# A change to a kernel

A Trainium2 kernel in raw Bass. Each change is traced through the code before it is run; then its result is given, and at the end why.

## The inputs

From the reference program:

~~~python
D_MODEL = 1024
BATCH = 1
SEQ = 2048
DEPTH = 2
HEAD_DIM = 64
SB_HEADS = 6
RET_HEADS = 6
MEM_HEADS = 4
MEM_TOKENS = 256
SB_WIDTH = SB_HEADS * HEAD_DIM
RET_WIDTH = RET_HEADS * HEAD_DIM
MEM_WIDTH = MEM_HEADS * HEAD_DIM
MIX_WIDTH = SB_WIDTH + RET_WIDTH + MEM_WIDTH
IN_WIDTH = 4 * SB_WIDTH + 4 * RET_WIDTH + 2 * MEM_WIDTH
Q_BLOCK = 128
RET_CHUNK = 128
ROPE_BASE = 10000.0
EPS = 1e-6
kernel_name = "hybrid_stickbreaking_retention_memory"
_drawn_inputs = setup_inputs
def setup_inputs(seed: int = 0) -> dict:
    key = jax.random.key(seed)
    ks = jax.random.split(key, 12)
    f32 = jnp.float32
    x = jax.random.normal(ks[0], (BATCH, SEQ, D_MODEL), f32)
    mem = jax.random.normal(ks[1], (BATCH, MEM_TOKENS, D_MODEL), f32)
    offsets = jax.random.randint(ks[2], (BATCH, 1), 0, 1024, dtype=jnp.int32)
    positions = (jnp.arange(SEQ, dtype=jnp.int32)[None, :] + offsets).astype(jnp.int32)
    norm_g = 1.0 + 0.02 * jax.random.normal(ks[3], (DEPTH, D_MODEL), f32)
    w_in = jax.random.normal(ks[4], (DEPTH, D_MODEL, IN_WIDTH), f32) * D_MODEL ** -0.5
    w_out = jax.random.normal(ks[5], (DEPTH, MIX_WIDTH, D_MODEL), f32) * MIX_WIDTH ** -0.5
    mem_norm_g = 1.0 + 0.02 * jax.random.normal(ks[6], (DEPTH, D_MODEL), f32)
    w_mem_kv = jax.random.normal(ks[7], (DEPTH, D_MODEL, 2 * MEM_WIDTH), f32) * D_MODEL ** -0.5
    mem_q_norm_g = 1.0 + 0.02 * jax.random.normal(ks[8], (DEPTH, HEAD_DIM), f32)
    mem_k_norm_g = 1.0 + 0.02 * jax.random.normal(ks[9], (DEPTH, HEAD_DIM), f32)
    ret_norm_g = 1.0 + 0.02 * jax.random.normal(ks[10], (DEPTH, RET_WIDTH), f32)
    return {"x": x, "mem": mem, "positions": positions, "norm_g": norm_g, "w_in": w_in,
            "w_out": w_out, "mem_norm_g": mem_norm_g, "w_mem_kv": w_mem_kv,
            "mem_q_norm_g": mem_q_norm_g, "mem_k_norm_g": mem_k_norm_g, "ret_norm_g": ret_norm_g}
def setup_inputs(seed=0):
    import zlib
    import numpy as np
    out = dict(_drawn_inputs(seed))
    spreads = {}
    factors = {'mem_norm_g': 8.0, 'mem_q_norm_g': 8.0, 'mem_k_norm_g': 8.0, 'ret_norm_g': 5.699}
    for name, (base, spread) in spreads.items():
        noise = np.random.default_rng([zlib.crc32(name.encode()), seed]).standard_normal(out[name].shape)
        drawn = base * np.exp(spread * noise) if base else spread * noise
        out[name] = __import__('jax').numpy.asarray(drawn.astype(out[name].dtype))
    for name, factor in factors.items():
        out[name] = (out[name] * factor).astype(out[name].dtype)
    return out
~~~

## The kernel

This version passes the check below. Parts that the changes do not touch are left out, as marked.

~~~python
from contextlib import ExitStack
import numpy as np
import concourse.bass as bass
from concourse import mybir
F32 = mybir.dt.float32
F32R = mybir.dt.float32r
BF16 = mybir.dt.bfloat16
I32 = mybir.dt.int32
ALU = mybir.AluOpType
ACT = mybir.ActivationFunctionType
AX = mybir.AxisListType
P = 128
D_MODEL = 1024
SEQ = 2048
DEPTH = 2
HD = 64
SB_HEADS, RET_HEADS, MEM_HEADS = 6, 6, 4
MEM_TOKENS = 256
IN_WIDTH = (4 * SB_HEADS + 4 * RET_HEADS + 2 * MEM_HEADS) * HD
# ... lines 20 to 22 left out
TILES = SEQ // P
SPAN = 512
SPANS = SEQ // SPAN
NBLK = IN_WIDTH // P
SBP, RETP, MEMP = SB_HEADS // 2, RET_HEADS // 2, MEM_HEADS // 2
# ... lines 28 to 31 left out
SBV = len(ORDER)
ORDER += range(_SB + 2 * SBP, _SB + 3 * SBP)
RETV = len(ORDER)
# ... lines 35 to 51 left out
def constants():
# ... lines 53 to 59 left out
    for h in range(RET_HEADS):
        c[:, C_DEC + h * P:C_DEC + (h + 1) * P] = np.where(gap >= 0, np.exp(lg[h] * np.maximum(gap, 0)), 0) * HD ** -0.5
        c[:, C_KD + h] = np.exp(lg[h] * (P - 1 - i)) * HD ** -0.5
        rows = slice((h % 2) * HD, (h % 2 + 1) * HD)
        c[rows, C_QD + h // 2 * P:C_QD + (h // 2 + 1) * P] = np.exp(lg[h] * (i + 1))[None, :]
        c[rows, C_CD + h // 2] = np.exp(lg[h] * P)
# ... lines 66 to 70 left out
def build(nc, x, mem, positions, norm_g, w_in, w_out, mem_norm_g, w_mem_kv, mem_q_norm_g, mem_k_norm_g,
          ret_norm_g, consts, out):
    proj = nc.dram_tensor("proj", (NBLK * P, SEQ), F32, kind="Internal").ap()
# ... lines 74 to 88 left out
class Phase:
# ... lines 90 to 99 left out
    def sem(self, name):
        s = self.stack.enter_context(self.nc.semaphore(f"{self.name}_{name}"))
        self.sems.append(s)
        return s
# ... lines 104 to 112 left out
def prologue(nc, cst, x_in, x_run, mem, positions, mem_norm_g, w_mem_kv, gq, gk, consts, rotary, mem_k, mem_v):
# ... lines 114 to 117 left out
    with Phase(nc, "pro") as ph:
# ... lines 119 to 140 left out
        cst_in, pos_in, mem_in, g_in, qk_in = (ph.sem(n) for n in ("cst_in", "pos_in", "mem_in", "g_in", "qk_in"))
        w_loaded = [ph.sem(f"w_loaded{l}") for l in range(DEPTH)]
        x_copied, stored = ph.sem("x_copied"), ph.sem("stored")
        table_ready, table_stored = ph.sem("table_ready"), ph.sem("table_stored")
        sq_ready, root_ready, turned, kv_ready, k_turned = (
            ph.sem(n) for n in ("sq_ready", "root_ready", "turned", "kv_ready", "k_turned"))
        dve, act = ph.sem("dve"), ph.sem("act")
        var_ready, rows_ready, cols_ready, kn_ready, out_ready, ang_ready = (
            ph.sem(n) for n in ("var_ready", "rows_ready", "cols_ready", "kn_ready", "out_ready", "ang_ready"))
# ... lines 150 to 175 left out
        def _(pool):
            pool.wait_ge(mem_in, 16)
            for i in range(4):
                rows = slice(i * SEQ // 4, (i + 1) * SEQ // 4)
                pool.dma_start(x_run[rows, :], x_in[rows, :]).then_inc(x_copied, 16)
# ... lines 181 to 295 left out
def project(nc, cst, layer, x_run, norm_g, w_in, rotary, proj, proj_lo):
    XR = 4
    PAIRS = NBLK // 2
    with Phase(nc, "prj") as ph:
# ... lines 300 to 306 left out
        var, y, t, lv = (ph.sb(n, [P, TILES]) for n in ("var", "y", "t", "lv"))
# ... lines 308 to 314 left out
        x_loaded = [ph.sem(f"x_loaded{i}") for i in range(XR)]
        w_loaded = [ph.sem(f"w_loaded{i}") for i in range(2)]
        g_loaded, table_loaded = ph.sem("g_loaded"), ph.sem("table_loaded")
        stored = [ph.sem(f"stored{c}") for c in range(SPANS)]
        lo_stored = [ph.sem(f"lo_stored{c}") for c in range(SPANS)]
        squared, var_ready, log_ready, root_ready, dve, x_scaled = (
            ph.sem(n) for n in ("squared", "var_ready", "log_ready", "root_ready", "dve", "x_scaled"))
        x_turned, hg_ready, hi_ready, lo_ready = (ph.sem(n) for n in ("x_turned", "hg_ready", "hi_ready", "lo_ready"))
        whi_ready, wlo_ready, acc_ready, evacuated, copied, sig_ready, rotated = (
            ph.sem(n) for n in ("whi_ready", "wlo_ready", "acc_ready", "evacuated", "copied", "sig_ready", "rotated"))
# ... lines 325 to 342 left out
        def _(sp):
# ... lines 344 to 349 left out
            def store(kind, n, c, at):
                if c == 0 and 2 <= n + 1 < NBLK:
                    load_w(n + 1)
                cols = slice(c * SPAN, (c + 1) * SPAN)
                if kind == "rotate":
                    sp.wait_ge(rotated, at - SPANS * RETQ + 1)
                else:
                    sp.wait_ge(evacuated, at + 1)
                sp.dma_start(proj[n * P:(n + 1) * P, cols], stage[:, c, :]).then_inc(stored[c], 16)
                if kind == "split":
                    sp.dma_start(proj_lo[n * P:(n + 1) * P, cols], extra[:, c, :]).then_inc(lo_stored[c], 16)
            sp.dma_start(g_c[:, :], norm_g[bass.ds(layer, 1)].rearrange("o (c p) -> (o p) c", p=P),
                         allow_slow_non_contiguous=True).then_inc(g_loaded, 16)
            for i in range(TILES):
# ... lines 364 to 368 left out
            sp.wait_ge(x_turned, TILES)
            for i in range(2):
                sp.dma_start(table[:, i, :], rotary[i * P:(i + 1) * P, :]).then_inc(table_loaded, 16)
            for kind, n0, n1 in KINDS:
                for pair in range(n0 // 2, n1 // 2):
                    for slot, c, at, _ in parts(pair):
                        store(kind, 2 * pair + slot, c, at)
# ... lines 376 to 379 left out
        def _(act):
            def w_split(pair, slot):
# ... lines 382 to 384 left out
                elif not (isinstance(pair, int) and pair == 0):
# ... lines 386 to 408 left out
            for i in range(TILES + 3):
                if i < TILES:
# ... lines 411 to 414 left out
                if 0 <= i - 1 < TILES:
# ... lines 416 to 420 left out
                if 0 <= i - 3 < TILES:
# ... lines 422 to 428 left out
        def _(pool):
            def w_split(pair, slot):
# ... lines 431 to 434 left out
                elif not (isinstance(pair, int) and pair == 0):
# ... lines 436 to 446 left out
            for j in range(TILES):
# ... lines 448 to 454 left out
        def _(v):
# ... lines 456 to 460 left out
            def evacuate(kind, n, c, at, a):
# ... lines 462 to 467 left out
                elif kind == "rotate":
                    cols = slice(c * SPAN, (c + 1) * SPAN)
# ... lines 470 to 473 left out
                    nc.vector.tensor_tensor(to, a[:, :], table[:, 0, cols], ALU.mult)
                    for q in range(4):
                        src, dst = slice((q ^ 1) * 32, (q ^ 1) * 32 + 32), slice(q * 32, q * 32 + 32)
                        ins = nc.vector.tensor_tensor(extra[dst, c, :], a[src, :], table[src, 1, cols], ALU.mult)
                    ins.then_inc(evacuated, 1)
                elif kind == "plain":
                    v.wait_ge(acc_ready, at + 1)
                    v.wait_ge(stored[c], n * 16)
                    nc.vector.tensor_copy(to, a[:, :]).then_inc(evacuated, 1)
                else:
                    v.wait_ge(sig_ready, (n - GATE0) * SPANS + c + 1)
                    nc.vector.tensor_tensor(to, a[:, :], to, ALU.mult).then_inc(evacuated, 1)
            def blocks(pair, kind, last):
                for slot, c, at, bank in parts(pair):
                    evacuate(kind, 2 * pair + slot, c, at, ps_a[bank])
            v.wait_ge(g_loaded, 16)
            for i in range(TILES + 2):
                if i < TILES:
                    v.wait_ge(squared, i + 1)
                    nc.vector.tensor_scalar(var[:, i:i + 1], var[:, i:i + 1], 1.0 / D_MODEL, EPS, ALU.mult, ALU.add).then_inc(var_ready, 1)
                if 0 <= i - 1 < TILES:
                    j = i - 1
                    v.wait_ge(root_ready, j + 1)
                    v.wait_ge(var_ready, j + 1)
                    s = slice(j, j + 1)
                    step(nc.vector.tensor_tensor(t[:, s], y[:, s], y[:, s], ALU.mult))
                    step(nc.vector.scalar_tensor_tensor(t[:, s], t[:, s], -0.5, var[:, s], ALU.mult, ALU.mult))
                    step(nc.vector.scalar_tensor_tensor(y[:, s], t[:, s], 1.5, y[:, s], ALU.add, ALU.mult))
                    nc.vector.tensor_scalar(x_t[:, j % XR, :], x_t[:, j % XR, :], y[:, s], None, ALU.mult).then_inc(x_scaled, 1)
                if 0 <= i - 2 < TILES:
                    j = i - 2
                    v.wait_ge(x_turned, j + 1)
                    if j >= 2:
                        v.wait_ge(lo_ready, j - 1)
                    nc.vector.tensor_tensor(hg[:, j % 2, :, :], ps_t[j % 2][:, :, :], wide(g_c[:, :], P), ALU.mult).then_inc(hg_ready, 1)
            by_pairs(v, blocks)
        @block.tensor
        def _(pe):
            def turn(j):
                pe.wait_ge(x_scaled, j + 1)
                if j >= 2:
                    pe.wait_ge(hg_ready, j - 1)
                for k in range(KC):
                    mm = nc.tensor.transpose(ps_t[j % 2][:, k, :], x_t[:, j % XR, k * P:(k + 1) * P], cst[:, C_ID:C_ID + P])
                mm.then_inc(x_turned, 1)
            def matmuls(slot, c, a):
                for k in range(KC):
                    for i, (w, h) in enumerate(((w_hi, h_hi), (w_hi, h_lo), (w_lo, h_hi))):
                        mm = nc.tensor.matmul(a[:, :], w[:, slot, k, :], h[:, k, c * SPAN:(c + 1) * SPAN],
                                              start=k == 0 and i == 0, stop=k == KC - 1 and i == 2)
                mm.then_inc(acc_ready, 1)
            TURNS = ((6, 7), (8, 9), (10, 11), (12, 13, 14, 15), (), (), (), ())
            for j in range(6):
                turn(j)
            pe.wait_ge(whi_ready, 2)
            pe.wait_ge(wlo_ready, 2)
            for slot, c, at, bank in parts(0):
                if slot == 0:
                    pe.wait_ge(hi_ready, 4 * c + 4)
                    pe.wait_ge(lo_ready, 4 * c + 4)
                if at >= SPANS:
                    pe.wait_ge(evacuated, at - SPANS + 1)
                matmuls(slot, c, ps_a[bank])
                for j in TURNS[at]:
                    turn(j)
            with pe.Fori(1, PAIRS) as pair:
                for slot in range(2):
                    pe.wait_ge(whi_ready, 2 * pair + slot + 1)
                    pe.wait_ge(wlo_ready, 2 * pair + slot + 1)
                    for c in range(SPANS):
                        pe.wait_ge(evacuated, (2 * pair + slot - 1) * SPANS + c + 1)
                        matmuls(slot, c, ps_a[c])
class Unit:
    def __init__(self, n, t, h, lo, width, first, last):
        self.n, self.t, self.h, self.lo, self.width, self.first, self.last = n, t, h, lo, width, first, last
        self.row = t * SB_HEADS + h
def units():
    found = []
    for t in range(TILES):
        count = -(-(t + 1) * P // SPAN)
        cuts = [(t + 1) * u // count * P for u in range(count + 1)]
        for h in range(SB_HEADS):
            for u in range(count - 1, -1, -1):
                found.append(Unit(len(found), t, h, cuts[u], cuts[u + 1] - cuts[u], u == count - 1, u == 0))
    return found
# ... lines 559 to 565 stand in the diff
        n = first[t + 1] - first[t]
        for k, what in enumerate(SIDE):
            if what:
                side.setdefault(first[t] + k * n // len(SIDE), []).append((what, t + 1 if what == "turn_v" else t))
    B, W3 = 4, 3
    SIG, SCAN, WEIGH, TURN, SPLIT, PV, FOLD = range(1, 8)
    STEPS = len(U) + FOLD
    def at(n, stage):
        return (n - stage,) if 0 <= n - stage < len(U) else ()
    with Phase(nc, "mix") as ph:
        k_st = ph.sb("k_st", [P, SB_HEADS, SEQ], F32R)
        v_st = ph.sb("v_st", [P, TILES, SB_HEADS, 2, HD], F32R)
        v_in = ph.sb("v_in", [P, 2, SBP, P])
        r_in = ph.sb("r_in", [P, 2, 3 * RETP, P])
        q_hi = ph.sb("q_hi", [P, 2, SB_HEADS, P], F32R)
        q_lo = ph.sb("q_lo", [P, 2, SB_HEADS, P], F32R)
        eye = ph.sb("eye", [P, P], BF16)
        mask = ph.sb("mask", [P, P], BF16)
        beta = ph.sb("beta", [P, B, SPAN])
        keep = ph.sb("keep", [P, B, SPAN])
        stick = ph.sb("stick", [P, B, SPAN + 1])
        zero = ph.sb("zero", [P, SPAN])
        w_t = ph.sb("w_t", [P, W3, SPAN])
        wt = ph.sb("wt", [P, W3, SPAN // P, 2, P], F32R)
        f1 = ph.sb("f1", [HD, 2, 2 * P])
        f2 = ph.sb("f2", [P, 2, 2 * P])
        o_t = ph.sb("o_t", [P, 2, MIXP, P])
        q_bd = ph.sb("q_bd", [P, 2, RETP, 2 * P])
        q_dec = ph.sb("q_dec", [P, RETP, P])
        k_hat = ph.sb("k_hat", [P, RETP * P])
        r_v = ph.sb("r_v", [P, RETP * P])
        sc = ph.sb("sc", [P, RET_HEADS, P])
        state = ph.sb("state", [P, RETP, P])
        ps_z = [ph.ps(f"ps_z{i}", [P, SPAN]) for i in range(2)]
        ps_w = [ph.ps(f"ps_w{i}", [P, SPAN]) for i in range(2)]
        ps_o = [ph.ps(f"ps_o{i}", [P, 512]) for i in range(2)]
        ps_1 = ph.ps("ps_1", [P, 512])
        ps_2 = ph.ps("ps_2", [P, 512])
        names = ("consts_ready z_ready sig_ready scanned seeded weighted w_turned wt_hi wt_lo pv_ready folded1 folded2 "
                 "folded zeroed qdec_ready "
                 "v_turned v_hi v_lo k_turned rv_turned khat_ready rv_ready scores1_ready scores2_ready sc_ready out_ready "
                 "ret_copied kv_ready "
                 "state_decayed state_ready").split()
        s = {n: ph.sem(n) for n in names}
        (consts_ready, z_ready, sig_ready, scanned, seeded, weighted, w_turned, wt_hi, wt_lo, pv_ready, folded1, folded2,
         folded, zeroed, qdec_ready,
         v_turned, v_hi, v_lo, k_turned, rv_turned, khat_ready, rv_ready, scores1_ready, scores2_ready, sc_ready, out_ready,
         ret_copied, kv_ready,
         state_decayed, state_ready) = (s[n] for n in names)
        sb_loaded = [ph.sem(f"sb_loaded{i}") for i in range(2)]
        ret_loaded = [ph.sem(f"ret_loaded{i}") for i in range(2)]
        o_stored = [ph.sem(f"o_stored{i}") for i in range(2)]
        v_loaded = [ph.sem(f"v_loaded{i}") for i in range(2)]
        SB_DMAS, RET_DMAS = 6, 4
        block = ph.block()
        @block.sync
        def _(sp):
            his = proj[0:RETQ * P, :].rearrange("(h d) n -> d h n", d=HD)
            los = proj_lo.rearrange("(h d) n -> d h n", d=HD)
            values = proj[SBV * P:RETV * P, :].rearrange("(b p) n -> p b n", p=P)
            ret_qk = proj[RETQ * P:SBV * P, :].rearrange("(b p) n -> p b n", p=P)
# ... lines 627 to 664 stand in the diff
        def _(pe):
            def turn_v(t):
                if t >= TILES:
                    return
                pe.wait_ge(v_loaded[t % 2], 16 * (t // 2 + 1))
                if t == 1:
                    pe.wait_ge(v_lo, 1)
                if t >= 2:
                    pe.wait_ge(ret_copied, t - 1)
                for p in range(SBP):
                    mm = nc.tensor.transpose(ps_1[:, p * P:(p + 1) * P], v_in[:, t % 2, p, :], cst[:, C_ID:C_ID + P])
                mm.then_inc(v_turned, 1)
            def turn_k(t):
                pe.wait_ge(ret_loaded[t % 2], 16 * RET_DMAS * (t // 2 + 1))
                pe.wait_ge(v_lo, min(t + 2, TILES))
                pe.wait_ge(v_hi, min(t + 2, TILES))
                if t == TILES - 1:
                    pe.wait_ge(ret_copied, t)
                for p in range(RETP):
                    mm = nc.tensor.transpose(ps_1[:, p * P:(p + 1) * P], r_in[:, t % 2, RETP + p, :], cst[:, C_ID:C_ID + P])
                mm.then_inc(k_turned, 1)
            def turn_rv(t):
                if t >= 1:
                    pe.wait_ge(state_ready, t)
                for p in range(RETP):
                    mm = nc.tensor.transpose(ps_2[:, p * P:(p + 1) * P], r_in[:, t % 2, 2 * RETP + p, :], cst[:, C_ID:C_ID + P])
                mm.then_inc(rv_turned, 1)
            def scores1(t):
                pe.wait_ge(khat_ready, t + 1)
                for p in range(2):
                    mm = nc.tensor.matmul(ps_1[:, p * 2 * P:(p + 1) * 2 * P], r_in[:, t % 2, RETP + p, :], q_bd[:, t % 2, p, :],
                                          start=True, stop=True)
                mm.then_inc(scores1_ready, 1)
            def scores2(t):
                pe.wait_ge(rv_ready, t + 1)
                nc.tensor.matmul(ps_2[:, 0:2 * P], r_in[:, t % 2, RETP + 2, :], q_bd[:, t % 2, 2, :],
                                 start=True, stop=True).then_inc(scores2_ready, 1)
            def ret_out(p):
                def out(t):
                    pe.wait_ge(sc_ready, 2 * t + 2)
                    pe.wait_ge(qdec_ready, t + 1)
                    cols = slice(p * P, (p + 1) * P)
                    if t:
                        nc.tensor.matmul(ps_1[:, cols], state[:, p, :], q_dec[:, p, :], start=True, stop=False, skip_group_check=True)
                    for i in range(2):
                        rows = slice(i * HD, (i + 1) * HD)
                        mm = nc.tensor.matmul(ps_1[rows, cols], r_v[:, p * P + i * HD:p * P + (i + 1) * HD], sc[:, 2 * p + i, :],
                                              start=not t, stop=True, skip_group_check=True)
                    if p == RETP - 1:
                        mm.then_inc(out_ready, 1)
                return out
            def kv(t):
                for p in range(RETP):
                    cols = slice(p * P, (p + 1) * P)
                    mm = nc.tensor.matmul(ps_2[:, cols], k_hat[:, cols], r_v[:, cols], start=True, stop=True)
                mm.then_inc(kv_ready, 1)
            jobs = {"turn_v": turn_v, "turn_k": turn_k, "turn_rv": turn_rv, "scores1": scores1, "scores2": scores2,
                    "out0": ret_out(0), "out1": ret_out(1), "out2": ret_out(2), "kv": kv}
            pe.wait_ge(consts_ready, 4)
            turn_v(0)
            for n in range(STEPS):
                for m in at(n, TURN):
                    pe.wait_ge(weighted, m + 1)
                    if m >= 2:
                        pe.wait_ge(wt_lo, m - 1)
                    for b in range(U[m].width // P):
                        mm = nc.tensor.transpose(ps_w[m % 2][:, b * P:(b + 1) * P], w_t[:, m % W3, b * P:(b + 1) * P], cst[:, C_ID:C_ID + P])
                    mm.then_inc(w_turned, 1)
                for m in at(n, 0):
                    u = U[m]
                    if m == first[u.t]:
                        pe.wait_ge(sb_loaded[u.t % 2], 16 * SB_DMAS * (u.t // 2 + 1))
                    if m >= 2:
                        pe.wait_ge(sig_ready, m - 1)
                    z, keys = ps_z[m % 2][:, 0:u.width], k_st[:, u.h, u.lo:u.lo + u.width]
                    nc.tensor.matmul(z, q_hi[:, u.t % 2, u.h, :], keys, start=True, stop=False)
                    mm = nc.tensor.matmul(z, q_lo[:, u.t % 2, u.h, :], keys, start=False, stop=not u.first)
                    if u.first:
                        mm = nc.tensor.matmul(ps_z[m % 2][:, u.width - P:u.width], eye[:, :], mask[:, :], start=False, stop=True)
                    mm.then_inc(z_ready, 1)
                for m in at(n, PV):
                    u = U[m]
                    pe.wait_ge(wt_lo, m + 1)
                    if u.first and u.h == 0:
                        pe.wait_ge(v_hi, u.t + 1)
                        pe.wait_ge(v_lo, u.t + 1)
                    if u.first and u.row >= 2:
                        pe.wait_ge(folded2, u.row - 1)
                    for b in range(u.width // P):
                        mm = nc.tensor.matmul(ps_o[u.row % 2][:, 0:2 * P],
                                              v_st[:, u.lo // P + b, u.h, :, :].rearrange("p a d -> p (a d)"),
                                              wt[:, m % W3, b, :, :].rearrange("p a q -> p (a q)"),
                                              start=u.first and b == 0, stop=u.last and b == u.width // P - 1)
                    mm.then_inc(pv_ready, 1)
                for what, t in side.get(n, ()):
                    jobs[what](t)
        @block.scalar
        def _(act):
            def turn_v(t):
                if t >= TILES:
                    return
                act.wait_ge(v_turned, t + 1)
                nc.scalar.copy(v_st[:, t, :, 0, :], ps_1[:, 0:SBP * P].rearrange("p (h d) -> p h d", d=HD)).then_inc(v_hi, 1)
            def copy_rv(t):
                act.wait_ge(rv_turned, t + 1)
                if t:
                    act.wait_ge(kv_ready, t)
                nc.scalar.copy(r_v[:, :], ps_2[:, 0:RETP * P]).then_inc(rv_ready, 1)
            def ret_out(t):
                act.wait_ge(out_ready, t + 1)
                if t >= 2:
                    act.wait_ge(o_stored[t % 2], 16 * (t // 2))
                nc.scalar.copy(o_t[:, t % 2, SBP:MIXP, :], ps_1[:, 0:RETP * P].rearrange("p (b n) -> p b n", n=P)).then_inc(ret_copied, 1)
            jobs = {"turn_v": turn_v, "turn_rv": copy_rv, "out2": ret_out}
            turn_v(0)
            for n in range(STEPS + 1):
                for m in at(n, SPLIT):
                    act.wait_ge(w_turned, m + 1)
                    if m >= W3:
                        act.wait_ge(pv_ready, m - W3 + 1)
                    blocks = U[m].width // P
                    nc.scalar.copy(wt[:, m % W3, 0:blocks, 0, :], ps_w[m % 2][:, 0:U[m].width].rearrange("p (b n) -> p b n", n=P)).then_inc(wt_hi, 1)
                for m in at(n, FOLD):
                    if U[m].last:
                        r = U[m].row
                        act.wait_ge(pv_ready, m + 1)
                        if r >= 2:
                            act.wait_ge(folded2, r - 1)
                        nc.scalar.copy(f1[:, r % 2, :], ps_o[r % 2][HD:P, 0:2 * P]).then_inc(folded1, 1)
                for m in at(n, SIG):
                    act.wait_ge(z_ready, m + 1)
                    if m >= B:
                        act.wait_ge(weighted, m - B + 1)
                        act.wait_ge(scanned, m - B + 1)
                    z = ps_z[m % 2][:, 0:U[m].width]
                    nc.scalar.activation(keep[:, m % B, 0:U[m].width], z, ACT.Sigmoid, scale=-HD ** -0.5)
                    nc.scalar.activation(beta[:, m % B, 0:U[m].width], z, ACT.Sigmoid, scale=HD ** -0.5).then_inc(sig_ready, 1)
                for what, t in side.get(n - 1, ()):
                    if what in jobs:
                        jobs[what](t)
        @block.vector
        def _(v):
            def turn_v(t):
                if t >= TILES:
                    return
                v.wait_ge(v_hi, t + 1)
                nc.vector.tensor_tensor(v_st[:, t, :, 1, :], ps_1[:, 0:SBP * P].rearrange("p (h d) -> p h d", d=HD),
                                        v_st[:, t, :, 0, :], ALU.subtract).then_inc(v_lo, 1)
            def decay_k(t):
                v.wait_ge(k_turned, t + 1)
                if t:
                    v.wait_ge(kv_ready, t)
                nc.vector.tensor_tensor(k_hat[:, :].rearrange("p (h d) -> p h d", d=HD),
                                        ps_1[:, 0:RETP * P].rearrange("p (h d) -> p h d", d=HD),
                                        wide(cst[:, C_KD:C_KD + RET_HEADS], HD), ALU.mult).then_inc(khat_ready, 1)
# ... lines 820 to 830 left out
            def add_state(t):
                v.wait_ge(kv_ready, t + 1)
                v.wait_ge(state_decayed, t + 1)
                for i in range(2):
                    rows, cols = slice(i * HD, (i + 1) * HD), slice(i * HD, (i + 1) * HD)
                    ins = nc.vector.tensor_tensor(state[rows, :, cols], ps_2[rows, 0:RETP * P].rearrange("p (b n) -> p b n", n=P)[:, :, cols],
                                                  state[rows, :, cols], ALU.add)
                ins.then_inc(state_ready, 1)
            jobs = {"turn_v": turn_v, "turn_k": decay_k, "scores1": decay_scores1, "scores2": decay_scores2, "kv": add_state}
# ... lines 840 to 844 left out
            turn_v(0)
            for n in range(STEPS + 1):
# ... lines 847 to 872 left out
                for m in at(n, FOLD):
                    if U[m].last:
# ... lines 875 to 879 left out
                        rows = slice((u.h % 2) * HD, (u.h % 2 + 1) * HD)
                        nc.vector.tensor_tensor(f2[rows, pair % 2, :], ps_o[r % 2][0:HD, 0:2 * P], f1[:, r % 2, :], ALU.add).then_inc(folded2, 1)
        @block.gpsimd
        def _(pool):
            def decay_q(t):
                pool.wait_ge(ret_loaded[t % 2], 16 * RET_DMAS * (t // 2 + 1))
# ... lines 886 to 894 left out
            jobs = {"turn_k": decay_q, "out2": decay_state}
# ... lines 896 to 916 left out
def emit(nc, cst, layer, proj, mixed, mem_k, mem_v, ret_norm_g, w_out, x_run):
    MT = MEM_TOKENS // P
    R, XR = 4, 3
    NR = RETP * P
    NVAR = NR + MEM_HEADS
    with Phase(nc, "emt") as ph:
# ... lines 923 to 951 left out
        s = {n: ph.sem(n) for n in names}
# ... lines 953 to 955 left out
        w_loaded = [ph.sem(f"w_loaded{c}") for c in range(ALLP)]
        loaded = [ph.sem(f"loaded{i}") for i in range(R)]
        x_loaded = [ph.sem(f"x_loaded{i}") for i in range(XR)]
        stored = [ph.sem(f"stored{i}") for i in range(XR)]
        DMAS = 3
        block = ph.block()
        STEPS = range(-2, TILES)
        W_STEPS = (range(ALLP // 2), range(ALLP // 2, ALLP))
        def here(t):
            return 0 <= t < TILES
        @block.sync
        def _(sp):
# ... lines 968 to 971 left out
            def load(t):
                at, cols = t % R, slice(t * P, (t + 1) * P)
                if t >= R:
                    sp.wait_ge(split_lo, t - R + 1)
                sp.dma_start(m[:, at, 0:MIXP, :], mix_v[:, :, cols]).then_inc(loaded[at], 16)
                sp.dma_start(m[:, at, MIXP:ALLP, :], mem_q[:, :, cols]).then_inc(loaded[at], 16)
                sp.dma_start(g[:, at, :, :], gates[:, :, cols]).then_inc(loaded[at], 16)
# ... lines 979 to 982 left out
            load(0)
# ... lines 984 to 987 left out
            for t in range(1, R):
# ... lines 989 to 991 left out
                load(t)
            load_x(0)
            for t in range(TILES + 1):
                if here(t + R):
                    load(t + R)
# ... lines 997 to 1001 left out
            for i in range(XR):
                sp.wait_ge(stored[i], 16 * len(range(i, TILES, XR)))
# ... lines 1004 to 1057 left out
        def _(v):
# ... lines 1059 to 1098 left out
            def add(t, half):
# ... lines 1100 to 1102 left out
                cols = slice(half * 512, (half + 1) * 512)
                nc.vector.tensor_tensor(x_t[:, t % XR, cols], ps_y[2 * (t % 2) + half][:, :], x_t[:, t % XR, cols], ALU.add).then_inc(added, 1)
# ... lines 1105 to 1107 left out
            for i in range(2):
                rows = slice(i * HD, (i + 1) * HD)
                nc.vector.tensor_copy(kb_raw[rows, :, i, :], k_raw[rows, :, :]).then_inc(kb_ready, 1)
# ... lines 1111 to 1133 left out
            add(TILES - 1, 1)
# ... lines 1135 to 1159 left out
        def _(pe):
# ... lines 1161 to 1186 left out
            def attend(t):
# ... lines 1188 to 1190 left out
                for h in range(MEM_HEADS):
                    rows = slice((h % 2) * HD, (h % 2 + 1) * HD)
                    for b in range(MT):
                        mm = nc.tensor.matmul(ps_att[rows, (h // 2) * P:(h // 2 + 1) * P], m_v[:, b, h * HD:(h + 1) * HD],
                                              prob_t[:, h, b, :], start=b == 0, stop=b == MT - 1)
                mm.then_inc(attended, 1)
            def project_part(t, part):
# ... lines 1198 to 1203 left out
                cols = slice(half * 512, (half + 1) * 512)
                for c in range(quarter * ALLP // 2, (quarter + 1) * ALLP // 2):
                    if t == 0 and part < 2:
                        pe.wait_ge(wlo_ready, c + 1)
                    for i, (a, w) in enumerate(((m_hi, wo_hi), (m_hi, wo_lo), (m_lo, wo_hi))):
                        mm = nc.tensor.matmul(ps_y[2 * (t % 2) + half][:, :], a[:, t % 2, c, :], w[:, c, cols],
# ... lines 1210 to 1246 left out
~~~

## The check

Each version is built for the chip and then run in the instruction-level simulator with its race detector on. The run must end, and the outputs must be finite and agree with the reference within bounds. A version can fail by a data race, a semaphore race, a deadlock, NaN or inf, wrong values, a read of memory that it has not written, or a refusal by the build. The simulator fills memory that was never written with NaN and refuses most reads of bytes that still belong to an earlier tile.

## Change 1, to the kernel above

~~~diff
--- before.py
+++ after.py
@@ -559,7 +559,7 @@
 def mix(nc, cst, proj, proj_lo, mixed):
     U = units()
     first = [next(u.n for u in U if u.t == t) for t in range(TILES)] + [len(U)]
-    SIDE = ("turn_v", "", "", "", "turn_k", "turn_rv", "", "", "", "scores1", "scores2", "", "", "", "out0", "", "out1", "",
+    SIDE = ("", "turn_v", "", "", "turn_k", "turn_rv", "", "", "", "scores1", "scores2", "", "", "", "out0", "", "out1", "",
             "out2", "", "kv", "", "", "")
     side = {}
     for t in range(TILES):
@@ -627,38 +627,53 @@
             ret_q = proj[RETQ * P:(RETQ + RETP) * P, :].rearrange("(b i d) n -> i d b n", i=2, d=HD)
             ret_v = proj[RETV * P:MEMQ * P, :].rearrange("(b p) n -> p b n", p=P)
             to = mixed.rearrange("(b p) n -> p b n", p=P)
-            def load(t):
+            def load_v(t):
+                if t >= 2:
+                    sp.wait_ge(v_turned, t - 1)
+                sp.dma_start(v_in[:, t % 2, :, :], values[:, :, t * P:(t + 1) * P]).then_inc(v_loaded[t % 2], 16)
+            def load_k(t):
                 at, cols = t % 2, slice(t * P, (t + 1) * P)
                 for half, of in enumerate((his, los)):
                     rows = slice(half * HD, (half + 1) * HD)
                     sp.dma_start(k_st[rows, :, cols].bitcast(F32), of[:, SB_HEADS:2 * SB_HEADS, cols]).then_inc(sb_loaded[at], 16)
+            def load_q(t):
+                at, cols = t % 2, slice(t * P, (t + 1) * P)
                 if t >= 2:
                     sp.wait_ge(z_ready, first[t - 1])
                 for q, of in ((q_hi, his), (q_lo, los)):
                     for half in range(2):
                         rows = slice(half * HD, (half + 1) * HD)
                         sp.dma_start(q[rows, at, :, :].bitcast(F32), of[:, 0:SB_HEADS, cols]).then_inc(sb_loaded[at], 16)
-                if t >= 2:
-                    sp.wait_ge(v_turned, t - 1)
-                sp.dma_start(v_in[:, at, :, :], values[:, :, cols]).then_inc(v_loaded[at], 16)
+            def load_ret(t):
+                at, cols = t % 2, slice(t * P, (t + 1) * P)
                 if t >= 2:
                     sp.wait_ge(scores2_ready, t - 1)
                     sp.wait_ge(qdec_ready, t - 1)
-                else:
+                elif t == 0:
                     sp.wait_ge(zeroed, 1)
                 for i in range(2):
                     rows, at_cols = slice(i * HD, (i + 1) * HD), slice(i * P, (i + 1) * P)
                     sp.dma_start(q_bd[rows, at, :, at_cols], ret_q[i, :, :, cols]).then_inc(ret_loaded[at], 16)
                 sp.dma_start(r_in[:, at, 0:2 * RETP, :], ret_qk[:, :, cols]).then_inc(ret_loaded[at], 16)
                 sp.dma_start(r_in[:, at, 2 * RETP:3 * RETP, :], ret_v[:, :, cols]).then_inc(ret_loaded[at], 16)
-            load(0)
-            load(1)
-            for t in range(TILES):
-                if t + 2 < TILES:
-                    load(t + 2)
+            def store(t):
                 sp.wait_ge(folded, SBP * (t + 1))
                 sp.wait_ge(ret_copied, t + 1)
                 sp.dma_start(to[:, :, t * P:(t + 1) * P], o_t[:, t % 2, :, :]).then_inc(o_stored[t % 2], 16)
+            for t in range(2):
+                load_v(t)
+                load_k(t)
+                load_q(t)
+                load_ret(t)
+            for t in range(TILES + 1):
+                if t + 2 < TILES:
+                    load_v(t + 2)
+                    load_k(t + 2)
+                    load_ret(t + 2)
+                if t:
+                    store(t - 1)
+                if t + 2 < TILES:
+                    load_q(t + 2)
             for i in range(2):
                 sp.wait_ge(o_stored[i], 16 * TILES // 2)
         @block.tensor
~~~

### Trace

1. The diff, in order.
 - `SIDE`: "turn_v" moves from slot 0 to slot 1 of 24; this touches `ps_1`, `v_turned`, `v_hi`, `v_lo`.
 - `load` splits into `load_v` (`v_in`, `v_loaded`), `load_k` (`k_st`, `sb_loaded`), `load_q` (`q_hi`, `q_lo`, `sb_loaded`) and `load_ret` (`q_bd`, `r_in`, `ret_loaded`).
 - In `load_ret`, `else` becomes `elif t == 0` around `sp.wait_ge(zeroed, 1)`.
 - `store(t)` becomes a function (`o_t`, `o_stored`).
 - The loop runs TILES + 1 trips: v, k and ret of t+2, then `store(t - 1)`, then `load_q(t + 2)`.

2. `SIDE` positions are `first[t] + k * n // 24`. Tiles 0-3 have n = 6, 4-7 have 12, 8-11 have 18, 12-15 have 24. For slot 1 the offset is 0, 0, 0 and 1. Only tiles 12 to 15 move, by one step. Slot 4 ("turn_k") sits at offset 1, 2, 3, 4, so "turn_v" still precedes it.

3. Does the moved `turn_v` overwrite `ps_1` too early or arrive too late? For tile 12, `turn_v(13)` waits `ret_copied` 12, the copy of `out2(11)`, the last earlier use of the bank. `turn_k(12)` waits `v_lo` and `v_hi` at 14, so both readers have finished. The consumer in PV waits `v_hi` and `v_lo` at u.t + 1. The order holds; `turn_v(16)` returns on every engine shown.

4. Does `load_ret(1)` lose its guard? SP issues `load_ret(0)` first, and that waits `zeroed` 1. SP does not go past the wait, so `load_ret(1)` is dispatched after the same count. The removed wait asked for the same value and added nothing.

5. Is anything overwritten now that `store(t-1)` no longer precedes the loads of t+2?
 - `v_in`: `load_v(2)` waits `v_turned` 1, attached to the last transpose of `turn_v(0)`; `load_v(15)` waits 14. The Trainium skill's TensorE page says MATMULs start and complete in program order, so the earlier transposes are covered.
 - `r_in`, `q_bd`: `load_ret(2)` waits `scores2_ready` 1 and `qdec_ready` 1. PE order is turn_k, turn_rv, scores1, scores2, so scores2 is the last PE reader. The pool's body is partly left out, but `qdec_ready` is its signal and the same count is kept.
 - `q_hi`, `q_lo`: `load_q(2)` waits `z_ready` first[1] = 6, after all units of tile 0. `load_q(15)` waits first[14], after tile 13.
 - `k_st`: each tile's columns are written once. Tile t reads columns below (t+1)*128; `load_k(t+2)` writes from (t+2)*128. No overlap exists.

6. Does SP's new order close a cycle? first = 0, 6, 12, 18, 24, 36, ...
 - Trip 0: `load_v(2)` needs turn_v(0), before step 0; `load_ret(2)` needs scores2(0), step 2; `load_q(2)` needs z 6, after step 5. PE needs q(2) at step 12.
 - Trip 1: `load_ret(3)` needs scores2(1), step 8; `store(0)` needs `folded` 3, where unit 5 has PV at PE step 11 and its fold on ScalarE and VectorE at step 12; `load_q(3)` needs z 12. PE needs q(3) at step 18.
 - Trip 2: scores2(2), step 14; `store(1)` needs unit 11, PV at step 17, fold at 18; `load_q(4)` needs z 18, after step 17. PE blocks at step 24 at the earliest, so all of that is reachable.
 The fold for `store(t-1)` comes seven steps after the last unit of tile t-1, step first[t]+6. Tile t+1 is the next tile to run, and its q was issued in trip t-1, so no producer of that fold waits on trip t.

7. Can `o_t` hold up the stores? ScalarE's `ret_out(t)` waits `o_stored[t % 2]` at 16*(t//2), which is `store(t-2)`. That store is issued in trip t-1. Apart from the store's own folds, the most SP waits for before it is scores2(t-1), `load_ret(t+1)`'s condition, which precedes `ret_out(t)`. No cycle. The last trips: 14, 15 and 16 load nothing and store 13, 14 and 15. Each `o_stored` gets 8 stores, 128, which is the final wait.

8. Is early data still early enough? `turn_v(t+1)` in tile t needs `load_v(t+1)` from trip t-1. Trip t-1 starts after `load_q(t)`, whose condition is z first[t-1]; for tile 4, v(5) comes in trip 3, after q(4) at z 18, and its turn is at step 24. That is ahead. The ret data of t+2 now goes out in the middle of tile t.

9. Can `sb_loaded` be met by the wrong increments? Each tile posts 2 k and 4 q DMAs, 96, and PE waits 96*(t//2+1). The issue order on SP is k0 q0 k1 q1 k2 q2 k3 q3, exactly the old order on both semaphores. `load_k(t+2)` is issued after `load_q(t+1)` (z first[t]) and `v_turned` t+1. Neither proves that PE has passed its wait for tile t at step first[t], because turn_v(t) ran in tile t-1. Formerly `store(t-1)` came first for t >= 1; its folds need PV at step first[t]+5, which is past that wait. That ordering is lost for t >= 1.

10. How serious is that? The Trainium skill's DMA page states that completion is not FIFO per issuing engine and advises one semaphore per in-flight slot, so k(t+2)'s 32 could in principle fill in for a late q(t). In time, q(t) is issued at z first[t-1] and k(t+2) only at z first[t], a whole tile later. For t = 0 the old `load(2)` sent k(2) on `sb_loaded[0]` after only `zeroed`. That version ran clean, so the detector evidently does not object to later increments from the same SP queue. The new t = 0 case is better guarded, by `v_turned` 1. The exposure reaches later tiles too; a residual doubt about a semaphore race stays.

11. `v_loaded` and `ret_loaded`: `load_v(t+2)` follows `v_turned` t+1, so PE has passed its wait; `load_ret(t+2)` follows scores2(t) and qdec(t), whose engines have already waited on `ret_loaded`. These are ordered. New operands: none; all DMA shapes are as before.

12. Weighing: buffers are guarded by the same counts, no cycle appears, and the stores and loads number the same. The riskiest new access is `load_k(t+2)` raising `sb_loaded` ahead of PE's wait for tile t; the unchanged SP issue order, with `v_turned` and the z wait in front, is what carries it. The forecast is that it passes, with a semaphore race as the alternative.

Verdict before the run: it passes the check (chance of passing: 75 in 100).

### Result

The version failed with a semaphore race.

~~~text
SemaphoreRace: SP (I-2658) increments semaphore 187:mix_sb_loaded0 from 96 to 112 and is not ordered after PE (I-2924)'s wait for it >= 96, which can be met by SP (I-2634) (incremented it to 16), SP (I-2635) (incremented it to 32), SP (I-2636) (incremented it to 48), SP (I-2637) (incremented it to 64), SP (I-2638) (incremented it to 80), SP (I-2639) (incremented it to 96) and also by SP (I-2635) (incremented it to 32), SP (I-2636) (incremented it to 48), SP (I-2637) (incremented it to 64), SP (I-2638) (incremented it to 80), SP (I-2639) (incremented it to 96) and this update: on hardware the wait may pass after either.
~~~

## Trying a fix

Step 9 found it. SP I-2658 is `load_k(2)` raising `mix_sb_loaded0` from 96 to 112. `v_turned` 1 comes from `turn_v(0)`, before PE I-2924's wait for 96, so it could replace I-2634. Step 9's t >= 1 gap is the same slip. `load_k` needs a later PE signal.

~~~diff
--- before.py
+++ after.py
@@ -669,6 +669,6 @@
                 if t + 2 < TILES:
                     load_v(t + 2)
+                    load_ret(t + 2)
                     load_k(t + 2)
-                    load_ret(t + 2)
                 if t:
                     store(t - 1)
~~~

`load_ret(t + 2)` waits `scores2_ready` t+1. PE posts that in tile t's side work, after its `sb_loaded` wait at step first[t], so both k increments and the later q increments follow that wait for every t. Counts, buffers and the order of stores stay. No cycle appears: scores2(t) needs only data issued in earlier trips, and k(t+2) is first read at first[t+2]. The remaining risk is a second race on a semaphore with a left-out waiter. Chance of passing: 90 in 100.

The patched version passed the check.

The run confirms that the swap removes the race at t = 0, and the same order covers later tiles; the patched version was not run on a chip. It cures the fault and keeps the early loads and late stores. It gives up issuing k(t+2) before `scores2(t)` and the `qdec_ready` signal. Another place was `load_k`, with a wait on `z_ready` at `first[t - 2] + 1` for t >= 2.

## Why change 1 failed

By the checker's rule, an increment that a wait did not count but could also be met by must be ordered after that wait or after the increments it counted; `load_k(2)` followed neither. On a chip, the Trainium skill's DMA page says, a later DMA's early completions can fill a shared count, here letting PE read unlanded `k_st` or `q_hi`. Before the change, no printed wait ordered k(2) after PE's wait for 96; why that version passed is not settled.

The trace in hindsight. Step 9 found the semaphore and the missing order. Step 10 dismissed it: "That version ran clean, so the detector evidently does not object to later increments from the same SP queue." One clean run was turned into a checker rule, against the DMA page's warning that the step itself cites.

Step 10 also says "The new t = 0 case is better guarded, by `v_turned` 1." As a guard for this wait that is false: `turn_v(0)` is called before `for n in range(STEPS)`. Step 9 had said that `v_turned` t+1 does not prove that PE has passed its wait, and step 6 had placed `turn_v(0)` before step 0.

Step 12 repeats the error by naming "`v_turned` and the z wait in front" as what carries the access. For k(2) no z wait stands in front: the first is in `load_q(2)`, issued later. Writing out SP's trip 0 beside PE's start would have shown this before the run. The patched version puts a PE signal from after the wait in that place.

To carry over. When a load is split and reordered while its parts share a counting semaphore, check that each later increment is ordered after the waiting engine's earlier wait, for instance by a signal that the engine posts after it, or after the increments that the wait counts. A clean run of similar code does not supply that order.
